# A change to a kernel

A Trainium2 kernel in raw Bass. Each change is traced through the code before it is run; then its result is given, and at the end why.

## The inputs

From the reference program:

~~~python
D_MODEL = 1024
BATCH = 1
SEQ = 256
DEPTH = 2
CHUNK = 64
Q_BLOCK = 128
HEAD_DIM = 64
NORM_EPS = 1e-6
NEG_INF = -1e30
MLA_HEADS = 6
MLA_NOPE = 64
MLA_ROPE = 32
MLA_V = 64
Q_LORA = 256
KV_LORA = 128
ROPE_THETA = 10000.0
SB_HEADS = 5
FOX_HEADS = 5
N_BRANCH = 3
PEER_HEADS = 8
N_KEYS = 128
N_EXPERTS = N_KEYS * N_KEYS
D_KEY = 256
HALF_KEY = D_KEY // 2
PEER_TOPK = 16
PEER_BLOCK = 128
SB_W = SB_HEADS * HEAD_DIM
FOX_W = FOX_HEADS * HEAD_DIM
MLA_OUT = MLA_HEADS * MLA_V
MLA_QK = MLA_NOPE + MLA_ROPE
IN_SPLITS = (Q_LORA, KV_LORA, MLA_ROPE, SB_W, SB_W, SB_W, FOX_W, FOX_W, FOX_W, FOX_HEADS, N_BRANCH * D_MODEL)
D_IN = sum(IN_SPLITS)
IN_OFFSETS = tuple(int(o) for o in np.cumsum(IN_SPLITS)[:-1])
kernel_name = 'hybrid_mla_stickbreak_fox_peer'
_drawn_inputs = setup_inputs
def setup_inputs(seed: int = 0) -> dict:
    key = jax.random.key(seed)
    ks = jax.random.split(key, 24)
    f32 = jnp.float32
    def w(k, shape, fan_in):
        return jax.random.normal(k, shape, f32) * (fan_in ** -0.5)
    def gain(k, shape):
        return 1.0 + 0.05 * jax.random.normal(k, shape, f32)
    L = DEPTH
    x = jax.random.normal(ks[0], (BATCH, SEQ, D_MODEL), f32)
    offs = jax.random.randint(ks[1], (BATCH, 1), 0, 64, dtype=jnp.int32) * CHUNK
    positions = (offs + jnp.arange(SEQ, dtype=jnp.int32)[None, :]).astype(jnp.int32)
    return {
        'x': x,
        'positions': positions,
        'norm1_g': gain(ks[2], (L, D_MODEL)),
        'w_in': w(ks[3], (L, D_MODEL, D_IN), D_MODEL),
        'mla_q_norm_g': gain(ks[4], (L, Q_LORA)),
        'w_uq': w(ks[5], (L, Q_LORA, MLA_HEADS * MLA_QK), Q_LORA),
        'mla_kv_norm_g': gain(ks[6], (L, KV_LORA)),
        'w_ukv': w(ks[7], (L, KV_LORA, MLA_HEADS * (MLA_NOPE + MLA_V)), KV_LORA),
        'fox_b_f': 3.0 + 1.0 * jax.random.normal(ks[8], (L, FOX_HEADS), f32),
        'w_o_mla': w(ks[9], (L, MLA_OUT, D_MODEL), MLA_OUT),
        'w_o_sb': w(ks[10], (L, SB_W, D_MODEL), SB_W),
        'w_o_fox': w(ks[11], (L, FOX_W, D_MODEL), FOX_W),
        'b_gate': 0.1 * jax.random.normal(ks[12], (L, N_BRANCH * D_MODEL), f32),
        'w_out': w(ks[13], (L, D_MODEL, D_MODEL), D_MODEL),
        'norm2_g': gain(ks[14], (L, D_MODEL)),
        'peer_w_q': w(ks[15], (L, D_MODEL, PEER_HEADS * D_KEY), D_MODEL),
        'peer_sub_keys': w(ks[16], (L, 2, N_KEYS, HALF_KEY), HALF_KEY),
        'peer_u': w(ks[17], (L, N_EXPERTS, D_MODEL), D_MODEL),
        'peer_v': w(ks[18], (L, N_EXPERTS, D_MODEL), PEER_HEADS),
        'final_norm_g': gain(ks[19], (D_MODEL,)),
    }
def setup_inputs(seed=0):
    import zlib
    import numpy as np
    out = dict(_drawn_inputs(seed))
    spreads = {}
    factors = {}
    for name, (base, spread) in spreads.items():
        noise = np.random.default_rng([zlib.crc32(name.encode()), seed]).standard_normal(out[name].shape)
        drawn = base * np.exp(spread * noise) if base else spread * noise
        out[name] = __import__('jax').numpy.asarray(drawn.astype(out[name].dtype))
    for name, factor in factors.items():
        out[name] = (out[name] * factor).astype(out[name].dtype)
    return out
~~~

## The kernel

This version passes the check below. Parts that the changes do not touch are left out, as marked.

~~~python
from contextlib import ExitStack
import numpy as np
import concourse.bass as bass
from concourse import mybir
F32 = mybir.dt.float32
F32R = mybir.dt.float32r
I32 = mybir.dt.int32
U32 = mybir.dt.uint32
ALU = mybir.AluOpType
ACT = mybir.ActivationFunctionType
AX = mybir.AxisListType
P = 128
D = 1024
KD = D // P
SEQ = 256
NT = SEQ // P
DEPTH = 2
CHUNK = 64
HD = 64
# ... lines 20 to 22 left out
MH, MNOPE, MROPE, MV = 6, 64, 32, 64
MQK = MNOPE + MROPE
QL, KVL = 256, 128
SH, FH = 5, 5
# ... lines 27 to 31 left out
NG = 3 * D // P
SCALE_A = float(MQK) ** -0.5
SCALE_H = float(HD) ** -0.5
# ... lines 35 to 38 left out
M_MLA, M_FOX, M_STRICT, M_TRIU, M_END = 0, 256, 512, 768, 1024
# ... lines 40 to 43 left out
JOBS = (
# ... lines 45 to 52 left out
       for br, (s, r) in enumerate((("w_o_mla", P), ("w_o_sb", 64), ("w_o_fox", 64)))]
# ... lines 54 to 56 left out
NJ = len(JOBS)
J_GATE = [j for j, x in enumerate(JOBS) if x[0] == "gate"]
J_WO = J_GATE[-1] + 1
J_WOUT = J_WO + 6
J_WQ = J_WOUT + 4
# ... lines 62 to 69 left out
GROUPS = [groups_of(j) for j in range(NJ)]
FIRST = [sum(len(g) for g in GROUPS[:j]) for j in range(NJ + 1)]
NBANK = 3
HEADS = (MH, SH, FH)
UNITS = [(br, qt) for br in range(3) for qt in range(NT)]
def pt_batches(u):
# ... lines 76 to 81 stand in the diff
def gb(l, n): return 2 * DEPTH * KD + l * NG + n
def gq(l, k): return 2 * DEPTH * KD + DEPTH * NG + 2 * l + k
def gkv(l): return 2 * DEPTH * KD + DEPTH * NG + 2 * DEPTH + l
NVEC = gkv(DEPTH)
NU = len(UNITS)
# ... lines 87 to 90 left out
PER_LAYER = {
    "masks": 16, "keys": 16,
    "whi": NJ, "wlo": NJ,
    "pj": FIRST[NJ],
    "ss": 2 * NT, "ms": 2, "rt": 2, "xn": 2,
    "xT": KD, "hhi": 2 * KD, "hlo": 2 * KD,
    "cms": 2, "crt": 1, "cn": 1, "cT": 1, "chi": 3, "clo": 3,
    "rope": 1, "mT": 6, "mTc": 6,
    "score": NU, "sfree": NU, "kz": 2,
    "ab": 2, "sb_w": 2, "ex": 2,
# ... lines 101 to 112 left out
def build(nc, t_in, out):
# ... lines 114 to 119 left out
    with ctx:
# ... lines 121 to 124 left out
        vecT = at("vecT", [P, 88], 25856)
        trig = at("trig", [P, NT, 2, 16], 26208)
        st = at("st", [P, 104], 26464)
        ident = cst[:, C_ID:C_ID + P]
# ... lines 129 to 131 left out
        lf = st[:, 62:72].rearrange("p (t h) -> p t h", t=NT)
        nlf = st[:, 72:82].rearrange("p (t h) -> p t h", t=NT)
        cumq = st[:, 82:92].rearrange("p (t h) -> p t h", t=NT)
# ... lines 135 to 170 left out
        A = at("A", [P, MH, SEQ], M0)
# ... lines 172 to 174 left out
        PT = at("PT", [P, 12, P], M0 + 12288)
# ... lines 176 to 180 left out
        gates = at("gates", [P, NG, SEQ], Q0)
# ... lines 182 to 197 left out
        y_hi = at("y_hi", [P, KD, SEQ], X0, F32R)
        y_lo = at("y_lo", [P, KD, SEQ], X0 + 8192, F32R)
        O0 = X0 + 31744
        o_hi = at("o_hi", [P, 3, 3, SEQ], O0, F32R)
        o_lo = at("o_lo", [P, 3, 3, SEQ], O0 + 9216, F32R)
        c_hi = at("c_hi", [P, 3, SEQ], O0, F32R)
        c_lo = at("c_lo", [P, 3, SEQ], O0 + 3072, F32R)
        pq = at("pq", [P, 2 * PH, SEQ], O0)
        masks = at("masks", [P, M_END], O0 + 18432)
# ... lines 207 to 211 left out
        turns = at("turns", [P, NT, 16], M0 + 832)
        half_s = at("half_s", [P, NT, 16], M0 + 960)
        gain_f = at("gain_f", [P, D], M0 + 1088)
        y_out = at("y_out", [P, NT, D], M0 + 8192)
# ... lines 216 to 222 stand in the diff
        s_bootT = sem("s_bootT")
        s_vecT = sem("s_vecT")
        s_ang = sem("s_ang")
        s_sin = sem("s_sin")
# ... lines 227 to 247 left out
            def had(self, name, i=0):
                if name == "land":
                    return self.l * total[i]
                if name == "free":
                    return self.l * ((FIRST[NJ] - i + NBANK - 1) // NBANK)
                return self.l * (16 * NK // 2 if name in ("landu", "landv") else PER_LAYER[name])
# ... lines 254 to 261 left out
        def _(sp):
# ... lines 263 to 270 left out
            sp.dma_start(st[:, 92:92 + DEPTH * FH], t_in["fox_b_f"].rearrange("l h -> (l h)").partition_broadcast(P)).then_inc(s_boot, 16)
            for l in range(DEPTH):
# ... lines 273 to 275 left out
                sp.dma_start(masks[:, :], t_in["consts"][:, C_END:C_END + M_END]).then_inc(s["masks"], 16)
                for j, (name, src, c0, w, kt, last, _) in enumerate(JOBS):
                    if j >= NRAW:
                        sp.wait_ge(s["wlo"], s.had("wlo") + j - NRAW + 1)
                    if name == "wq" and JOBS[j - 1][0] == "wout":
                        sp.wait_ge(s["ylo"], s.had("ylo") + KD)
# ... lines 282 to 286 left out
                sp.wait_ge(s["ylo"], s.had("ylo") + KD)
# ... lines 288 to 339 left out
        def _(act):
            count = [0]
            def link(ins):
                count[0] += 1
                ins.then_inc(s_act, 1)
                act.wait_ge(s_act, count[0])
            act.wait_ge(s_bootT, 1)
            act.activation(vecT[:, 0:NVEC], ps[:, 0, 0:NVEC], ACT.Copy).then_inc(s_vecT, 1)
            act.wait_ge(s_ang, 1)
            act.activation(trig[:, :, 1, :], ang[:, :, :], ACT.Sin).then_inc(s_sin, 1)
            act.activation(half_s[:, :, :], ang[:, :, :], ACT.Sin, scale=0.5).then_inc(s_sin, 1)
            for l in range(DEPTH):
                s = L[l]
                def split_hi(j):
                    act.wait_ge(s["land"][j % NRAW], s.had("land", j % NRAW) + landed[j])
                    if j >= 2:
                        act.wait_ge(s["pj"], s.had("pj") + FIRST[j - 1])
                    ps_ = parts(j)
                    for rows, k0, k1 in ps_:
                        ins = act.activation(chunk(wb_hi[j % 2], j)[0:rows, k0:k1, :],
                                             chunk(raw[j % NRAW], j)[0:rows, k0:k1, :], ACT.Copy)
                    ins.then_inc(s["whi"], 1)
                def evac(j, n):
# ... lines 363 to 365 left out
                    act.wait_ge(s["pj"], s.had("pj") + g + 1)
# ... lines 367 to 369 left out
                    elif name in ("qs", "qf"):
                        ins = act.activation(qT[0:rows, int(name == "qf"), n, :], src, ACT.Copy,
                                             scale=SCALE_H if name == "qs" else 1.0)
# ... lines 373 to 376 left out
                    ins.then_inc(s["free"][g % NBANK], 1)
                def evacuated(j):
                    for g in range(FIRST[j + 1] - NBANK, FIRST[j + 1]):
                        act.wait_ge(s["free"][g % NBANK], s.had("free", g % NBANK) + g // NBANK + 1)
                def norm_act(which, gain):
# ... lines 382 to 385 left out
                    if which == 1:
                        evacuated(J_WQ - 1)
# ... lines 388 to 390 left out
                    act.wait_ge(s["ms"], s.had("ms") + which + 1)
                    act.activation(rms[:, 0:NT], msq[:, 0:NT], ACT.Sqrt).then_inc(s["rt"], 1)
                    for k in range(KD):
                        if k % 2 == 0:
# ... lines 395 to 410 stand in the diff
                        ins.then_inc(s["ex"], 1)
                        return
                    act.wait_ge(s["pmax"], s.had("pmax") + (u + 1 if br == 0 else u - 1))
                    for h in range(H):
                        ins = act.activation(A[:, h, 0:N], A[:, h, 0:N], ACT.Exp, bias=nmx[:, h:h + 1],
# ... lines 416 to 436 stand in the diff
                        ins = act.activation(o_hi[0:64, br, 2, cols], ps_o[0:64, 2, :], ACT.Copy)
                    ins.then_inc(s["ohi"], 1)
                norm_act(0, g1)
                for j in range(3):
                    split_hi(j)
                evacuated(1)
# ... lines 443 to 449 left out
                split_hi(3)
# ... lines 451 to 453 left out
                for k in range(3):
                    c = gq(l, k) if k < 2 else gkv(l)
                    act.activation(c_hi[:, k, :], ps_norm[:, k, :], ACT.Copy, scale=vecT[:, c:c + 1]).then_inc(s["chi"], 1)
                split_hi(4)
                for n in range(3):
                    evac(3, n)
                split_hi(5)
                split_hi(6)
                split_hi(7)
                for n in range(6):
                    act.wait_ge(s["mT"], s.had("mT") + n + 1)
                    act.activation(mqk[0:MQK, n // 3, 2 * (n % 3):2 * (n % 3) + 2, :],
                                   ps_score[0:MQK, 2 * (n % 3):2 * (n % 3) + 2, :], ACT.Copy).then_inc(s["mTc"], 1)
                split_hi(8)
                for n in range(3):
                    evac(7, n)
                split_hi(9)
                for n in range(3):
                    evac(8, n)
                split_hi(10)
                act.wait_ge(s["fz"], s.had("fz") + 1)
# ... lines 475 to 489 stand in the diff
                        for n in range(4):
                            act.wait_ge(s["yacc"], s.had("yacc") + n + 1)
                            act.activation(y_hi[:, n, :], yacc[:, n, :], ACT.Copy).then_inc(s["yhi"], 1)
                split_hi(J_WOUT)
                for n in range(4):
                    act.wait_ge(s["yacc"], s.had("yacc") + 4 + n + 1)
                    act.activation(y_hi[:, 4 + n, :], yacc[:, n, :], ACT.Copy).then_inc(s["yhi"], 1)
                for j in range(J_WOUT + 1, J_WQ + 1):
                    split_hi(j)
# ... lines 499 to 501 left out
                for j in range(J_WQ, NJ):
                    if j + 1 < NJ:
                        split_hi(j + 1)
# ... lines 505 to 511 left out
                def selected(tt):
                    act.wait_ge(s["ge"], s.had("ge") + tt + 1)
                    act.activation(selv[:, :, :], selv[:, :, :], ACT.Exp).then_inc(s["gexp"], 1)
                def slots_in(tt):
                    act.wait_ge(s["slotT"], s.had("slotT") + tt + 1)
                    act.activation(slotT[:, :, tt * P:tt * P + P],
                                   ps[:, 2, 0:3 * P].rearrange("p (n t) -> p n t", n=3), ACT.Copy).then_inc(s["slotTc"], 1)
                def distances(g, i):
                    for t in range(4):
                        ins = act.activation(dist[i][:, t, :], iota, ACT.Abs, scale=-1.0,
                                             bias=slotT[:, 0, bass.ds(4 * g + t, 1)])
                    ins.then_inc(s["dist"], 1)
                def copy_a(g, i):
                    act.wait_ge(s["g"], s.had("g") + g + 1)
                    act.activation(G[:, bass.ds(4 * g, 4), :],
                                   ps[:, i, :].rearrange("p (t k) -> p t k", t=4), ACT.Copy).then_inc(s["gc"], 1)
                def copy_b(g, i):
                    act.wait_ge(s["gb"], s.had("gb") + g + 1)
                    act.activation(G[:, bass.ds(4 * g + P, 4), :],
                                   ps[:, 4 + i, :].rearrange("p (t k) -> p t k", t=4), ACT.Copy).then_inc(s["gcb"], 1)
                def first_keys(g, i, first=False, last=False):
# ... lines 533 to 539 left out
                    for t in range(4):
                        ins = act.activation(oh1[i][:, t, :], dist[i][:, t, :], ACT.Relu,
                                             scale=nweight[:, bass.ds(4 * g + t, 1)],
                                             bias=slotT[:, 2, bass.ds(4 * g + t, 1)])
# ... lines 544 to 549 left out
                act.activation(nweight[:, :], slotT[:, 2, 0:P], ACT.Copy, scale=-1.0).then_inc(s["nw"], 1)
# ... lines 551 to 604 left out
        def _(pe):
            pe.wait_ge(s_boot, 16 * 9)
            pe.transpose(ps[:, 0, 0:NVEC], vecs[0:NVEC, :], ident[0:NVEC, 0:NVEC]).then_inc(s_bootT, 1)
# ... lines 608 to 612 left out
            for l in range(DEPTH):
                s = L[l]
                def project(j, a_hi, a_lo, ready=None):
                    name, _, _, w, kt, last, tokens = JOBS[j]
                    pe.wait_ge(s["wlo"], s.had("wlo") + j + 1)
                    whi, wlo = chunk(wb_hi[j % 2], j), chunk(wb_lo[j % 2], j)
                    for n, (tt, c0, m) in enumerate(GROUPS[j]):
                        g = FIRST[j] + n
                        b = g % NBANK
                        if g >= NBANK:
                            pe.wait_ge(s["free"][b], s.had("free", b) + g // NBANK)
                        if ready is not None and n == 0 and not isinstance(ready, str):
                            pe.wait_ge(*ready)
                        for k in range(kt):
                            if ready == "norm1" and n == 0:
                                pe.wait_ge(s["hlo"], s.had("hlo") + k + 1)
                            if ready == "norm2" and n == 0:
                                pe.wait_ge(s["hlo"], s.had("hlo") + KD + k + 1)
                            r = P if k < kt - 1 else last
                            edge = dict(start=k == 0, stop=k == kt - 1)
                            if tokens:
                                t = slice(tt * P, tt * P + P)
                                mm = three(ps[:, b, 0:m], a_hi[:, k, t], a_lo[:, k, t],
                                           whi[:, k, c0:c0 + m], wlo[:, k, c0:c0 + m], **edge)
                            else:
                                mm = three(ps[0:m, b, 0:SEQ], whi[0:r, k, c0:c0 + m], wlo[0:r, k, c0:c0 + m],
                                           a_hi[0:r, k, :], a_lo[0:r, k, :], **edge)
                        mm.then_inc(s["pj"], 1)
                def norm_pe(which):
                    pe.wait_ge(s["xn"], s.had("xn") + which + 1)
                    for k in range(KD):
                        for tt in range(NT):
                            mm = pe.transpose(ps_norm[:, k, tt * P:tt * P + P], xn[:, tt, k * P:k * P + P], ident)
                        if k % 2:
                            mm.then_inc(s["xT"], 1)
                def scores(u):
                    br, qt = UNITS[u]
                    N = P * (qt + 1)
                    q = slice(qt * P, qt * P + P)
                    if u:
                        pe.wait_ge(s["sfree"], s.had("sfree") + u)
                    if u == 0:
                        pe.wait_ge(s["mTc"], s.had("mTc") + 6)
                    if u == NT:
                        pe.wait_ge(s["kz"], s.had("kz") + 2)
                    for h in range(HEADS[br]):
                        o = ps_score[:, h, 0:N]
                        if br == 0:
                            mm = pe.matmul(o, mqk[0:MQK, 0, h, q], mqk[0:MQK, 1, h, 0:N], start=True, stop=True)
                            continue
                        r = P if h < 4 else HD
                        mm = pe.matmul(o, qT[0:r, br - 1, h // 2, q], kT[0:r, br - 1, h, 0:N], start=True, stop=br == 1)
                        if br == 2:
                            mm = pe.matmul(o, nlf[:, 0, h:h + 1].to_broadcast([P, P]),
                                           masks[:, M_TRIU:M_TRIU + N], start=False, stop=qt == 0)
                            if qt == 1:
# ... lines 669 to 687 stand in the diff
                        for kt in range(qt + 1):
                            mm = pe.matmul(ps_o[r, h // 2, :], v[:, kt, h * HD:h * HD + HD],
                                           PT[:, h * (qt + 1) + kt, :], start=kt == 0, stop=kt == qt)
                    mm.then_inc(s["pv"], 1)
                norm_pe(0)
                project(0, h_hi, h_lo, "norm1")
                project(1, h_hi, h_lo)
                project(2, h_hi, h_lo)
                pe.wait_ge(s["cn"], s.had("cn") + 1)
                for k in range(3):
                    for tt in range(NT):
                        src = cq[:, tt, k * P:k * P + P] if k < 2 else ckv[:, tt, 0:KVL]
# ... lines 700 to 706 stand in the diff
                for n in range(6):
                    if n >= 3:
                        pe.wait_ge(s["mTc"], s.had("mTc") + n - 2)
                    for h in (2 * (n % 3), 2 * (n % 3) + 1):
                        for tt in range(NT):
                            src = q_tok[:, tt, h * MQK:h * MQK + MQK] if n < 3 else k_full[:, tt, h, :]
                            mm = pe.transpose(ps_score[0:MQK, h, tt * P:tt * P + P], src, ident)
                    mm.then_inc(s["mT"], 1)
# ... lines 715 to 736 stand in the diff
                    mm = pe.transpose(ps_o[:, i, :], keys[:, i, :], ident)
                mm.then_inc(s["keyT"], 1)
                for j in range(J_WQ, NJ):
                    project(j, h_hi, h_lo, "norm2" if j == J_WQ else None)
                pe.wait_ge(s["keyTc"], s.had("keyTc") + 1)
                for b in range(NBANK):
                    pe.wait_ge(s["free"][b], s.had("free", b) + (FIRST[NJ] - b + NBANK - 1) // NBANK)
                for tt in range(NT):
                    for b in range(4):
                        for i in range(4):
                            n = 4 * b + i
                            mm = pe.matmul(ps[:, 4 * tt + b, i * P:i * P + P], pq[:, n, tt * P:tt * P + P],
                                           keysT[:, n % 2, :], start=True, stop=True)
                        mm.then_inc(s["sc"], 1)
                def slots_out(tt):
# ... lines 752 to 756 left out
                    for n in range(3):
                        mm = pe.transpose(ps[:, 2, n * P:n * P + P], slots[:, n, :], ident)
                    mm.then_inc(s["slotT"], 1)
                def weights_a(g, i, reuse=True):
# ... lines 761 to 764 left out
                    for t in range(4):
                        mm = pe.matmul(ps[:, i, t * P:t * P + P], oh2[i][:, t, :], oh1[i][:, t, :],
                                       start=True, stop=True)
                    mm.then_inc(s["g"], 1)
                def weights_b(g, i, reuse=True):
# ... lines 770 to 773 left out
                    for t in range(4):
                        mm = pe.matmul(ps[:, 4 + i, t * P:t * P + P], oh2b[i % 2][:, t, :], oh1b[i % 2][:, t, :],
                                       start=True, stop=True)
                    mm.then_inc(s["gb"], 1)
# ... lines 778 to 793 left out
                def transpose_block(c, i, n):
                    pe.wait_ge(s["landu"][i], s.had("landu", i) + 16 * n + 16)
                    for k in range(KD):
                        mm = pe.transpose(ps_ut[:, k * P:k * P + P], u_raw[i][:, k * P:k * P + P], ident)
                    mm.then_inc(s["ut"], 1)
                def activations(c, i, first=False):
# ... lines 800 to 802 left out
                    for k in range(KD):
                        e = slice(k * P, k * P + P)
                        mm = three(ps[:, 2 + i, 0:SEQ], u_hi[i][:, e], u_lo[i][:, e], h_hi[:, k, :], h_lo[:, k, :],
                                   k == 0, k == KD - 1)
                    mm.then_inc(s["s"], 1)
                def combine(c, i, start=False, stop=False):
                    pe.wait_ge(s["wl"], s.had("wl") + c + 1)
                    for tt in range(NT):
# ... lines 811 to 815 left out
                        for hf in range(2):
                            o, d = ps[:, 4 + 2 * tt + hf, :], slice(512 * hf, 512 * hf + 512)
                            mm = pe.matmul(o, w_lo[i][:, t], v_hi[i][:, d], start=False, stop=stop)
# ... lines 819 to 845 left out
        def _(dve):
            count = [0]
            def link(ins):
                count[0] += 1
                ins.then_inc(s_dve, 1)
                dve.wait_ge(s_dve, count[0])
# ... lines 852 to 865 left out
            for l in range(DEPTH):
                s = L[l]
                def split_lo(j):
                    dve.wait_ge(s["whi"], s.had("whi") + j + 1)
                    for rows, k0, k1 in parts(j):
                        ins = dve.tensor_tensor(chunk(wb_lo[j % 2], j)[0:rows, k0:k1, :],
                                                chunk(raw[j % NRAW], j)[0:rows, k0:k1, :],
                                                chunk(wb_hi[j % 2], j)[0:rows, k0:k1, :].bitcast(F32), ALU.subtract)
                    ins.then_inc(s["wlo"], 1)
                def norm_dve(which, gain):
                    dve.wait_ge(s["ss"], s.had("ss") + NT * (which + 1))
                    dve.tensor_scalar(msq[:, 0:NT], ssq[:, 0:NT], 1.0 / D, EPS, ALU.mult, ALU.add).then_inc(s["ms"], 1)
# ... lines 878 to 882 left out
                    for k in range(KD):
                        if k % 2 == 0:
                            dve.wait_ge(s["hhi"], s.had("hhi") + which * KD + k + 2)
                        c = gain(l, k)
                        dve.scalar_tensor_tensor(out=h_lo[:, k, :], in0=ps_norm[:, k, :], scalar=vecT[:, c:c + 1],
                                                 in1=h_hi[:, k, :].bitcast(F32), op0=ALU.mult,
                                                 op1=ALU.subtract).then_inc(s["hlo"], 1)
                def group(j, n):
                    g = FIRST[j] + n
                    dve.wait_ge(s["pj"], s.had("pj") + g + 1)
                    return g % NBANK
                def evac_tokens(j, dst):
                    for n, (tt, c0, m) in enumerate(GROUPS[j]):
                        b = group(j, n)
                        w = min(m, dst.shape[-1])
                        ins = dve.tensor_copy(dst[:, tt, c0:c0 + w], ps[:, b, 0:w])
                        ins.then_inc(s["free"][b], 1)
                    return ins
# ... lines 901 to 913 stand in the diff
                    sin = trig[:, tt, 1, :].unsqueeze(1).to_broadcast([P, heads, w])
                    r = [rope_t[:, n, 0:heads, :] for n in range(4)]
                    dve.tensor_tensor(r[0], src[:, :, 0:w], cos, ALU.mult)
                    dve.tensor_tensor(r[1], src[:, :, w:2 * w], sin, ALU.mult)
# ... lines 918 to 920 left out
                    link(dve.tensor_tensor(dst[:, :, w:2 * w], r[2], r[3], ALU.add))
                def softmax_dve(u, part):
                    br, qt = UNITS[u]
                    H, N = HEADS[br], P * (qt + 1)
                    m0 = P * (1 - qt)
                    Au, Bu, Cu = (t[:, 0:H, 0:N] for t in (A, B, C))
                    zu = ps_score[:, 0:H, 0:N]
                    if br == 1:
                        strict = masks[:, M_STRICT + m0:M_STRICT + 2 * P].unsqueeze(1).to_broadcast([P, H, N])
                        if part == 0:
                            dve.wait_ge(s["ab"], s.had("ab") + qt + 1)
                            link(dve.scalar_tensor_tensor(out=Bu, in0=zu, scalar=0.0, in1=Au, op0=ALU.max, op1=ALU.add))
                            link(dve.tensor_tensor(Cu, Bu, strict, ALU.mult))
                            for h in range(H):
                                dve.tensor_tensor_scan(A[:, h, 0:N], C[:, h, 0:N], C[:, h, 0:N], 0.0, ALU.add, ALU.max)
                            ins = dve.tensor_tensor(Bu, zu, Bu, ALU.subtract)
                            ins.then_inc(s["sfree"], 1)
                            dve.wait_ge(s["sfree"], s.had("sfree") + u + 1)
                            dve.tensor_tensor(Bu, Bu, Au, ALU.add)
                            dve.tensor_scalar(ntot[:, 0:H], A[:, 0:H, N - 1], -1.0, None, ALU.mult).then_inc(s["sb_w"], 1)
                        else:
                            dve.wait_ge(s["ex"], s.had("ex") + qt + 1)
                            dve.tensor_tensor(Au, Au, strict, ALU.mult).then_inc(s["probs"], 1)
                        return
                    base_ = M_MLA if br == 0 else M_FOX
                    allow = masks[:, base_ + m0:base_ + 2 * P]
                    if part == 0:
                        dve.wait_ge(s["score"], s.had("score") + u + 1)
                        if u:
                            dve.wait_ge(s["pt"], s.had("pt") + PT0[u])
                        if br == 0:
                            ins = dve.tensor_tensor(Au, zu, allow.unsqueeze(1).to_broadcast([P, H, N]), ALU.add)
                        else:
                            for h in range(H):
                                ins = dve.scalar_tensor_tensor(out=A[:, h, 0:N], in0=ps_score[:, h, 0:N],
                                                               scalar=cumq[:, qt, h:h + 1], in1=allow,
                                                               op0=ALU.add, op1=ALU.add)
                        ins.then_inc(s["sfree"], 1)
                        dve.wait_ge(s["sfree"], s.had("sfree") + u + 1)
                        link(dve.tensor_reduce(mx[:, 0:H], Au, AX.X, ALU.max))
                        dve.tensor_scalar(nmx[:, 0:H], mx[:, 0:H], -(SCALE_A if br == 0 else SCALE_H), None,
                                          ALU.mult).then_inc(s["pmax"], 1)
                    else:
                        dve.wait_ge(s["pexp"], s.had("pexp") + (u + 1 if br == 0 else u - 1))
                        link(dve.reciprocal(rsum[:, 0:H], esum[:, 0:H]))
                        dve.tensor_tensor(Au, Au, rsum[:, 0:H].unsqueeze(2).to_broadcast([P, H, N]),
                                          ALU.mult).then_inc(s["probs"], 1)
                def pv_dve(u):
                    br, qt = UNITS[u]
# ... lines 970 to 975 left out
                    ins.then_inc(s["olo"], 1)
# ... lines 977 to 984 left out
                dve.tensor_scalar(msq[:, 1:4:2], ssq[:, 1:4:2], 1.0 / KVL, EPS, ALU.mult, ALU.add).then_inc(s["cms"], 1)
# ... lines 986 to 994 left out
                for k in range(3):
                    c = gq(l, k) if k < 2 else gkv(l)
                    dve.scalar_tensor_tensor(out=c_lo[:, k, :], in0=ps_norm[:, k, :], scalar=vecT[:, c:c + 1],
                                             in1=c_hi[:, k, :].bitcast(F32), op0=ALU.mult,
                                             op1=ALU.subtract).then_inc(s["clo"], 1)
# ... lines 1000 to 1002 left out
                for n, (tt, c0, m) in enumerate(GROUPS[5]):
                    b = group(5, n)
                    h0 = c0 // (MNOPE + MV)
                    src = ps[:, b, 0:m].rearrange("p (h e) -> p h e", h=3)
# ... lines 1007 to 1009 left out
                    ins.then_inc(s["free"][b], 1)
                split_lo(6)
                split_lo(7)
# ... lines 1013 to 1017 left out
                    ins = dve.tensor_copy(k_full[:, tt, :, MNOPE:], kr.to_broadcast([P, MH, MROPE]))
                ins.then_inc(s["rope"], 1)
                evac_tokens(6, v_s)
                split_lo(8)
# ... lines 1022 to 1057 stand in the diff
                            if br == 0:
                                dve.tensor_tensor(yacc[:, n, :], ps[:, b, 0:SEQ], gt, ALU.mult).then_inc(s["free"][b], 1)
                                continue
                            ins = dve.tensor_tensor(ytmp[:, n % 2, :], ps[:, b, 0:SEQ], gt, ALU.mult)
                            ins.then_inc(s["free"][b], 1)
                            g = FIRST[j] + n
                            dve.wait_ge(s["free"][b], s.had("free", b) + g // NBANK + 1)
                            ins = dve.tensor_tensor(yacc[:, n, :], yacc[:, n, :], ytmp[:, n % 2, :], ALU.add)
                            if br == 2:
                                ins.then_inc(s["yacc"], 1)
                    for n in range(4):
                        dve.wait_ge(s["yhi"], s.had("yhi") + 4 * hf + n + 1)
# ... lines 1070 to 1082 stand in the diff
                for tt in range(NT):
                    lists = [sc[:, tt, n * NK:n * NK + NK] for n in range(16)]
                    dve.wait_ge(s["scc"], s.had("scc") + tt + 1)
                    def top16(arrays, vals, idx):
                        for n, a in enumerate(arrays):
                            ins = dve.max(vals[:, n, 0:8], a)
                        link(ins)
                        for n, a in enumerate(arrays):
                            dve.max_index(idx[:, n, 0:8], vals[:, n, 0:8], a)
                        for n, a in enumerate(arrays):
                            ins = dve.match_replace(a, vals[:, n, 0:8], a, LOWEST)
                        link(ins)
                        for n, a in enumerate(arrays):
                            ins = dve.max(vals[:, n, 8:16], a)
                        link(ins)
                        for n, a in enumerate(arrays):
# ... lines 1099 to 1155 left out
                def one_hot(g, i, reuse=True):
                    if reuse:
                        dve.wait_ge(s["gb"], s.had("gb") + g - 1)
# ... lines 1159 to 1241 left out
~~~

## The check

Each version is built for the chip and then run in the instruction-level simulator with its race detector on. The run must end, and the outputs must be finite and agree with the reference within bounds. A version can fail by a data race, a semaphore race, a deadlock, NaN or inf, wrong values, a read of memory that it has not written, or a refusal by the build. The simulator fills memory that was never written with NaN and refuses most reads of bytes that still belong to an earlier tile.

## Change 1, to the kernel above

~~~diff
--- before.py
+++ after.py
@@ -76,6 +76,8 @@
     br, qt = UNITS[u]
     blocks = [(h, kt) for h in range(HEADS[br]) for kt in range(qt + 1)]
     return [blocks[n:n + 4] for n in range(0, len(blocks), 4)]
+def pt_bank(u, n):
+    return 6 + n % 2
 PT0 = [sum(len(pt_batches(v)) for v in range(u)) for u in range(len(UNITS) + 1)]
 def g1(l, k): return l * KD + k
 def g2(l, k): return (DEPTH + l) * KD + k
@@ -216,7 +218,6 @@
         ps = ctx.enter_context(nc.psum_tensor("ps", [P, 8, 512], F32))
         ps_score = ps[:, 3:6, :].rearrange("p b (h k) -> p (b h) k", k=SEQ)
         ps_norm = ps[:, 3:7, :].rearrange("p b (h k) -> p (b h) k", k=SEQ)
-        ps_pt = ps[:, 6, :]
         ps_o = ps[:, 7, :].rearrange("p (h k) -> p h k", k=P)
         ps_ut = ps[:, 0:2, :].rearrange("p b n -> p (b n)")
         s_boot = sem("s_boot")
@@ -395,16 +396,29 @@
                             act.wait_ge(s["xT"], s.had("xT") + (which * KD + k) // 2 + 1)
                         act.activation(h_hi[:, k, :], ps_norm[:, k, :], ACT.Copy,
                                        scale=vecT[:, gain(l, k):gain(l, k) + 1]).then_inc(s["hhi"], 1)
-                def softmax_act(u):
+                def evac_gates(j):
+                    for n in range(2):
+                        g = FIRST[j] + n
+                        k = 2 * (j - J_GATE[0]) + n
+                        c = gb(l, k)
+                        act.wait_ge(s["pj"], s.had("pj") + g + 1)
+                        act.activation(gates[:, k, :], ps[:, g % NBANK, 0:SEQ], ACT.Identity,
+                                       bias=vecT[:, c:c + 1]).then_inc(s["free"][g % NBANK], 1)
+                def stick_act(u):
+                    br, qt = UNITS[u]
+                    H, N = HEADS[br], P * (qt + 1)
+                    if br != 1:
+                        return
+                    act.wait_ge(s["score"], s.had("score") + u + 1)
+                    act.wait_ge(s["pt"], s.had("pt") + PT0[u])
+                    z = ps_score[:, 0:H, 0:N]
+                    link(act.activation(A[:, 0:H, 0:N], z, ACT.Abs))
+                    link(act.activation(A[:, 0:H, 0:N], A[:, 0:H, 0:N], ACT.Exp, scale=-1.0))
+                    act.activation(A[:, 0:H, 0:N], A[:, 0:H, 0:N], ACT.Ln, bias=1.0).then_inc(s["ab"], 1)
+                def exp_act(u):
                     br, qt = UNITS[u]
                     H, N = HEADS[br], P * (qt + 1)
                     if br == 1:
-                        act.wait_ge(s["score"], s.had("score") + u + 1)
-                        act.wait_ge(s["pt"], s.had("pt") + PT0[u])
-                        z = ps_score[:, 0:H, 0:N]
-                        link(act.activation(A[:, 0:H, 0:N], z, ACT.Abs))
-                        link(act.activation(A[:, 0:H, 0:N], A[:, 0:H, 0:N], ACT.Exp, scale=-1.0))
-                        act.activation(A[:, 0:H, 0:N], A[:, 0:H, 0:N], ACT.Ln, bias=1.0).then_inc(s["ab"], 1)
                         act.wait_ge(s["sb_w"], s.had("sb_w") + qt + 1)
                         for h in range(H):
                             ins = act.activation(A[:, h, 0:N], B[:, h, 0:N], ACT.Exp, bias=ntot[:, h:h + 1])
@@ -416,21 +430,22 @@
                                              scale=SCALE_A if br == 0 else SCALE_H,
                                              accum_out=esum[:, h:h + 1])
                     ins.then_inc(s["pexp"], 1)
-                def pv_act(u):
-                    br, qt = UNITS[u]
-                    H = HEADS[br]
+                def copy_probs(u):
                     if u:
                         act.wait_ge(s["pv"], s.had("pv") + u)
                     at_ = 0
                     for n, batch in enumerate(pt_batches(u)):
                         act.wait_ge(s["pt"], s.had("pt") + PT0[u] + n + 1)
                         m = len(batch)
-                        act.activation(PT[:, at_:at_ + m, :], ps_pt[:, 0:m * P].rearrange("p (m k) -> p m k", k=P),
+                        act.activation(PT[:, at_:at_ + m, :],
+                                       ps[:, pt_bank(u, n), 0:m * P].rearrange("p (m k) -> p m k", k=P),
                                        ACT.Copy).then_inc(s["ptc"], 1)
                         at_ += m
+                def pv_act(u):
+                    br, qt = UNITS[u]
                     act.wait_ge(s["pv"], s.had("pv") + u + 1)
                     cols = slice(qt * P, (qt + 1) * P)
-                    if H % 2 == 0:
+                    if HEADS[br] % 2 == 0:
                         ins = act.activation(o_hi[:, br, :, cols], ps_o[:, 0:3, :], ACT.Copy)
                     else:
                         act.activation(o_hi[:, br, 0:2, cols], ps_o[:, 0:2, :], ACT.Copy)
@@ -475,15 +490,24 @@
                 act.activation(lf[:, :, :], nlf[:, :, :], ACT.Exp, scale=1.0).then_inc(s["fe"], 1)
                 act.wait_ge(s["fe"], s.had("fe") + 1)
                 act.activation(lf[:, :, :], lf[:, :, :], ACT.Ln, bias=1.0).then_inc(s["fe"], 1)
-                for u in range(len(UNITS)):
-                    split_hi(10 + 2 * u + 1)
-                    softmax_act(u)
-                    split_hi(10 + 2 * u + 2)
-                    pv_act(u)
-                evacuated(J_WO - 1)
-                for br in range(3):
-                    act.activation(gates[:, 8 * br:8 * br + 8, :], gates[:, 8 * br:8 * br + 8, :],
-                                   ACT.Sigmoid).then_inc(s["sig"], 1)
+                for u in range(NU):
+                    exp_act(u)
+                    split_hi(11 + 2 * u)
+                    evac_gates(10 + 2 * u)
+                    split_hi(12 + 2 * u)
+                    copy_probs(u)
+                    if u + 1 < NU:
+                        stick_act(u + 1)
+                    evac_gates(11 + 2 * u)
+                    if u + 1 == NU:
+                        evacuated(J_WO - 1)
+                        for br in range(3):
+                            act.activation(gates[:, 8 * br:8 * br + 8, :], gates[:, 8 * br:8 * br + 8, :],
+                                           ACT.Sigmoid).then_inc(s["sig"], 1)
+                            if br == 0:
+                                pv_act(u)
+                    else:
+                        pv_act(u)
                 for j in range(J_WO + 1, J_WO + 6):
                     split_hi(j)
                     if j == J_WO + 3:
@@ -669,19 +693,22 @@
                                 mm = pe.matmul(ps_score[:, h, P:N], nlf[:, 1, h:h + 1].to_broadcast([P, P]),
                                                masks[:, M_TRIU:M_TRIU + P], start=False, stop=True)
                     mm.then_inc(s["score"], 1)
+                def transpose_probs(u):
+                    pe.wait_ge(s["probs"], s.had("probs") + u + 1)
+                    if u:
+                        pe.wait_ge(s["olo"], s.had("olo") + u)
+                    else:
+                        pe.wait_ge(s["cumc"], s.had("cumc") + 1)
+                    for n, batch in enumerate(pt_batches(u)):
+                        if PT0[u] + n > 1:
+                            pe.wait_ge(s["ptc"], s.had("ptc") + PT0[u] + n - 1)
+                        for i, (h, kt) in enumerate(batch):
+                            mm = pe.transpose(ps[:, pt_bank(u, n), i * P:i * P + P], A[:, h, kt * P:kt * P + P], ident)
+                        mm.then_inc(s["pt"], 1)
                 def pv(u):
                     br, qt = UNITS[u]
                     H = HEADS[br]
-                    pe.wait_ge(s["probs"], s.had("probs") + u + 1)
-                    for n, batch in enumerate(pt_batches(u)):
-                        if PT0[u] + n:
-                            pe.wait_ge(s["ptc"], s.had("ptc") + PT0[u] + n)
-                        for i, (h, kt) in enumerate(batch):
-                            mm = pe.transpose(ps_pt[:, i * P:i * P + P], A[:, h, kt * P:kt * P + P], ident)
-                        mm.then_inc(s["pt"], 1)
                     pe.wait_ge(s["ptc"], s.had("ptc") + PT0[u + 1])
-                    if u:
-                        pe.wait_ge(s["olo"], s.had("olo") + u)
                     v = (v_m, v_s, v_f)[br]
                     for h in range(H):
                         r = slice(64 * (h % 2), 64 * (h % 2) + 64)
@@ -700,7 +727,7 @@
                         mm = pe.transpose(ps_norm[:, k, tt * P:tt * P + P], src, ident)
                 mm.then_inc(s["cT"], 1)
                 project(3, h_hi, h_lo)
-                project(4, c_hi, c_lo, (s["clo"], 3))
+                project(4, c_hi, c_lo, (s["clo"], s.had("clo") + 3))
                 project(5, c_hi[:, 2:3, :], c_lo[:, 2:3, :])
                 project(6, h_hi, h_lo)
                 pe.wait_ge(s["rope"], s.had("rope") + 1)
@@ -715,22 +742,26 @@
                 for j in range(7, 10):
                     project(j, h_hi, h_lo)
                 pe.wait_ge(s["masks"], s.had("masks") + 16)
-                pe.wait_ge(s["lf"], s.had("lf") + 1)
-                pe.matmul(ps[:, 7, 0:FH], masks[:, M_TRIU:M_TRIU + P], lf[:, 0, :], start=True, stop=True)
-                pe.matmul(ps[:, 7, 8:8 + FH], masks[:, M_TRIU + P:M_TRIU + 2 * P], lf[:, 0, :], start=True, stop=False)
-                pe.matmul(ps[:, 7, 8:8 + FH], masks[:, M_TRIU:M_TRIU + P], lf[:, 1, :], start=False,
-                          stop=True).then_inc(s["cum"], 1)
-                pe.wait_ge(s["cumc"], s.had("cumc") + 1)
-                for u in range(len(UNITS)):
-                    scores(u)
+                scores(0)
+                for u in range(NU):
                     project(10 + 2 * u, h_hi, h_lo)
+                    if u == 0:
+                        pe.wait_ge(s["lf"], s.had("lf") + 1)
+                        pe.matmul(ps[:, 7, 0:FH], masks[:, M_TRIU:M_TRIU + P], lf[:, 0, :], start=True, stop=True)
+                        pe.matmul(ps[:, 7, 8:8 + FH], masks[:, M_TRIU + P:M_TRIU + 2 * P], lf[:, 0, :], start=True,
+                                  stop=False)
+                        pe.matmul(ps[:, 7, 8:8 + FH], masks[:, M_TRIU:M_TRIU + P], lf[:, 1, :], start=False,
+                                  stop=True).then_inc(s["cum"], 1)
+                    transpose_probs(u)
+                    if u + 1 < NU:
+                        scores(u + 1)
                     project(11 + 2 * u, h_hi, h_lo)
                     pv(u)
                 for j in range(J_WO, J_WO + 6):
                     br = (j - J_WO) % 3
-                    project(j, o_hi[:, br], o_lo[:, br], (s["olo"], 6))
+                    project(j, o_hi[:, br], o_lo[:, br], (s["olo"], s.had("olo") + NU))
                 for j in range(J_WOUT, J_WOUT + 4):
-                    project(j, y_hi, y_lo, (s["ylo"], KD))
+                    project(j, y_hi, y_lo, (s["ylo"], s.had("ylo") + KD))
                 norm_pe(1)
                 pe.wait_ge(s["keys"], s.had("keys") + 16)
                 for i in range(2):
@@ -901,13 +932,6 @@
                 def written(j):
                     for g in range(max(FIRST[j], FIRST[j + 1] - NBANK), FIRST[j + 1]):
                         dve.wait_ge(s["free"][g % NBANK], s.had("free", g % NBANK) + g // NBANK + 1)
-                def evac_gates(j):
-                    for n in range(2):
-                        b = group(j, n)
-                        k = 2 * (j - J_GATE[0]) + n
-                        c = gb(l, k)
-                        dve.tensor_scalar(gates[:, k, :], ps[:, b, 0:SEQ], vecT[:, c:c + 1], None,
-                                          ALU.add).then_inc(s["free"][b], 1)
                 def rotate(src, dst, tt, heads):
                     w = MROPE // 2
                     cos = trig[:, tt, 0, :].unsqueeze(1).to_broadcast([P, heads, w])
@@ -1022,36 +1046,37 @@
                 split_lo(9)
                 evac_tokens(9, v_f)
                 written(9)
-                split_lo(10)
                 f = v_f[:, :, W3:W3 + FH]
                 link(dve.tensor_tensor(f, f, bf[:, l, :].unsqueeze(1).to_broadcast([P, NT, FH]), ALU.add))
                 link(dve.tensor_scalar(nlf[:, :, :], f, -1.0, None, ALU.mult))
                 dve.tensor_tensor(nlf[:, :, :], nlf[:, :, :], f, ALU.min).then_inc(s["fz"], 1)
+                split_lo(10)
+                dve.wait_ge(s["masks"], s.had("masks") + 16)
+                softmax_dve(0, 0)
                 dve.wait_ge(s["fe"], s.had("fe") + 2)
                 link(dve.scalar_tensor_tensor(out=lf[:, :, :], in0=f, scalar=0.0, in1=lf[:, :, :], op0=ALU.min,
                                               op1=ALU.subtract))
                 link(dve.tensor_scalar(nlf[:, :, :], lf[:, :, :], -1.0 / SCALE_H, None, ALU.mult))
                 dve.tensor_scalar(lf[:, :, :], lf[:, :, :], 1.0 / SCALE_H, None, ALU.mult).then_inc(s["lf"], 1)
-                dve.wait_ge(s["cum"], s.had("cum") + 1)
-                dve.tensor_copy(cumq[:, :, :], ps[:, 7, 0:16].rearrange("p (t h) -> p t h", t=NT)[:, :, 0:FH])\
-                   .then_inc(s["cumc"], 1)
-                dve.wait_ge(s["masks"], s.had("masks") + 16)
-                for u in range(len(UNITS)):
-                    split_lo(10 + 2 * u + 1)
-                    softmax_dve(u, 0)
-                    evac_gates(10 + 2 * u)
+                for u in range(NU):
                     softmax_dve(u, 1)
-                    evac_gates(11 + 2 * u)
-                    split_lo(10 + 2 * u + 2)
+                    if u == 0:
+                        dve.wait_ge(s["cum"], s.had("cum") + 1)
+                        dve.tensor_copy(cumq[:, :, :], ps[:, 7, 0:16].rearrange("p (t h) -> p t h", t=NT)[:, :, 0:FH])\
+                           .then_inc(s["cumc"], 1)
+                        dve.wait_ge(s["cumc"], s.had("cumc") + 1)
+                    split_lo(11 + 2 * u)
+                    split_lo(12 + 2 * u)
+                    if u + 1 < NU:
+                        softmax_dve(u + 1, 0)
                     pv_dve(u)
                 for hf in range(2):
                     for br in range(3):
                         j = J_WO + 3 * hf + br
-                        if j > J_WO:
-                            split_lo(j)
+                        split_lo(j + 1)
                         dve.wait_ge(s["sig"], s.had("sig") + br + 1)
                         if hf == 1 and br == 0:
-                            dve.wait_ge(s["yhi"], s.had("yhi") + 4)
+                            dve.wait_ge(s["ylo"], s.had("ylo") + 4)
                         for n in range(4):
                             b = group(j, n)
                             gt = gates[:, 8 * br + 4 * hf + n, :]
@@ -1070,13 +1095,12 @@
                         dve.tensor_tensor(y_lo[:, 4 * hf + n, :], yacc[:, n, :],
                                           y_hi[:, 4 * hf + n, :].bitcast(F32), ALU.subtract).then_inc(s["ylo"], 1)
                 for j in range(J_WOUT, J_WOUT + 4):
-                    split_lo(j)
+                    split_lo(j + 1)
                     c0 = 256 * (j - J_WOUT)
                     for n in range(NT):
                         b = group(j, n)
                         xs = x[:, n, c0:c0 + 256]
                         dve.tensor_tensor(xs, xs, ps[:, b, 0:256], ALU.add).then_inc(s["free"][b], 1)
-                split_lo(J_WQ)
                 norm_dve(1, g2)
                 for j in range(J_WQ + 1, NJ):
                     split_lo(j)
~~~

### Trace

1. The diff in order.
- `pt_bank` gives bank 6 or 7; `ps_pt` is gone.
- ACT: `evac_gates` arrives from DVE (banks 0-2, `gates`, `free`). Softmax splits into `stick_act` and `exp_act`, and `pv_act` into `copy_probs` and `pv_act`.
- The ACT loop is reordered, with the sigmoids inside the last trip.
- PE: `transpose_probs` leaves `pv`, `scores(u + 1)` is issued ahead, and the cum matmuls move after `project(10)`.
- The `clo`, `olo` and `ylo` targets gain `s.had`.
- DVE: `softmax_dve(u + 1, 0)` runs before `pv_dve(u)`, `split_lo` runs one job ahead, and the `yhi` wait becomes `ylo`.

2. Batches per unit: heads 6, 5, 5 and qt 0, 1 give blocks 6, 12, 5, 10, 5, 10. Batches are 2, 3, 2, 3, 2, 3, so PT0 = 0, 2, 5, 7, 10, 12, 15. The bank follows the local n, while the wait is `ptc >= PT0[u] + n - 1`. Can a unit with three batches leave bank 6 uncopied when the next unit starts in bank 6? For u=2, n=0, the wait asks only for 4 of 5. But `pv(1)` earlier on PE waited for `ptc >= PT0[2]` = 5. For n=2 in u=1 the target is 3, so batch 2, the previous one in bank 6, is copied. The last trip u=5, n=2 asks for 13, and batch 12 is its n=0. Closed.

3. Bank 7 is also `ps_o` and the cum result. Unit 0, n=1 writes it after `pe.wait_ge(s["cumc"], ...)`, so the DVE copy to `cumq` has finished. `pv(u)` writes it after all copies are done (`ptc >= PT0[u + 1]`). The next `transpose_probs` waits `olo >= u`. DVE's read is therefore finished. The wait on `ohi` inside `pv_dve` is in left-out lines that the diff does not alter. The `start` flags clear a bank's bits: the cum group at columns 8-12 opens and continues with no other start between, and the pv groups run one after another.

4. Is ACT reading one bank while PE writes the other a conflict? The Trainium skill's PSUM page limits collisions to the same bank and quadrant, and 6 and 7 differ. `scores(u+1)` writes banks 3-5 after `sfree >= u + 1`. For the stick units `sfree` comes after `ab`, hence after the ACT `Abs` read.

5. Buffer A. DVE's `softmax_dve(u+1, 0)` waits `pt >= PT0[u+1]` for br 0 and 2; for br 1 `stick_act` has the same wait and DVE waits `ab`. So transposes of the old A are finished. PT: `copy_probs` waits `pv >= u`. `nmx` is rewritten after `pexp` was waited, and `esum` is overwritten only after the linked reciprocal. `ntot` and B for u=3 come after the `ex` wait of u=2. The address of C is left out; whether it shares bytes with PT cannot be told.

6. Deadlock, first trip. ACT: `split_hi(10)`, `fz`, two `fe`, `exp_act(0)`. DVE: `fz` incremented, `split_lo(10)`, `softmax_dve(0,0)` on score 1. PE issues `scores(0)` before `project(10)`, needing only `mTc` 6 and masks. DVE then gives `lf`, waits `pexp` 1, gives `probs`, waits `cum`. PE reaches cum after `project(10)`, whose banks ACT's job 8 and DVE's job 9 evacuations freed. ACT `evac_gates(10)` and `split_hi(12)` follow, so `split_lo(12)` passes. PE transposes, runs `scores(1)` on `sfree` 1, then `project(11)` with wlo 12. ACT copies two batches, evacuates job 11 and reaches `pv_act(0)`. DVE meets score 2 and pt 2, then `pv_dve(0)`. No cycle.

7. Middle trip u=1: `scores(2)` needs `sfree` 2, already given. ACT copies three batches, then `stick_act(2)` meets score 3 and pt 5, and gives `ab` 1; DVE continues to `sb_w` 1 and `pv_dve(1)`. `exp_act(2)` meets `sb_w` 1. For u=4, `pmax` target u-1 = 3 follows the two MLA increments.

8. Last trip u=5: `split_hi(22)` is J_WO. `evacuated(21)` covers the final count of all three banks, hence every gate write. Sigmoid 0 precedes `pv_act(5)`, which needs only PE's `pv(5)`. DVE's `split_lo(23)` needs `split_hi(23)`, issued after the sigmoids. All reachable.

9. `evac_gates` on ACT: `Identity` with a `[P,1]` SBUF bias and PSUM source is legal, and computes the same sum. Could increments of `free` from two engines be mixed up? PE writes group g only after group g-3 was freed, so the increments of one bank are ordered. What else lives at Q0 is left out, but the `pj` wait for job 10 follows `scores(0)` and the q/k transposes.

10. Lookahead: at j=22..27 DVE splits 23..28. `split_hi(j+1)` waits for job j-1, which DVE (for job 21, ACT) has already evacuated. `split_hi(25)` comes before ACT's wait on `yacc`, so `split_lo(25)` at br=2 passes. `split_hi(28)` precedes the second `yacc` waits. In the W_out loop 29..32 are split, each once; `norm_dve` then follows. The wb slots alternate, and `split_hi` guards reuse.

11. `yacc` reuse: `ylo >= 4` follows four subtractions, each after its `yhi`, so both readers are finished. Layer 1 targets: clo 3+3, ylo 8+8; olo counts six per layer, one per `pv_dve`. They are reachable and stricter than before.

12. `cumq` is read first at u=4, after DVE's own `cumc` wait; `nlf` is read by `scores(4)` after PE's `lf` wait.

13. No fault follows from the printed lines. The riskiest new access is the transpose into bank 7 beside `ps_o`, closed by the `olo`, `cumc` and `ptc` waits. What remains is aliasing in unseen address lines. The forecast is a pass.

Verdict before the run: it passes the check (chance of passing: 83 in 100).

### Result

The version passed the check.

## Why change 1 passed

A near version failed with a data race:

~~~text
RaceCondition: Single-core race (core 0)
READ(y_hi_130) without proper synchronization with prior op WRITE(y_hi_130) which is Activation instruction #1232, but this READ is only synchronized with Activation instructions through #1231.
Prior Instruction I-2118 : ACT Activation wait:S[s_yacc]>=13 out=[dt.float32r@y_hi_130_set+1024:[[2048, 128], [1, 256]]] in=[dt.float32@yacc_120_set:[[1024, 128], [1, 256]], 0, 1, 0] func=ActivationFunctionType.Copy  update:S[s_yhi]++1
[cut]
~~~

From that version to this one:

~~~diff
--- before.py
+++ after.py
@@ -728,5 +728,5 @@
                 mm.then_inc(s["cT"], 1)
                 project(3, h_hi, h_lo)
-                project(4, c_hi, c_lo, (s["clo"], 3))
+                project(4, c_hi, c_lo, (s["clo"], s.had("clo") + 3))
                 project(5, c_hi[:, 2:3, :], c_lo[:, 2:3, :])
                 project(6, h_hi, h_lo)
@@ -760,7 +760,7 @@
                 for j in range(J_WO, J_WO + 6):
                     br = (j - J_WO) % 3
-                    project(j, o_hi[:, br], o_lo[:, br], (s["olo"], 6))
+                    project(j, o_hi[:, br], o_lo[:, br], (s["olo"], s.had("olo") + NU))
                 for j in range(J_WOUT, J_WOUT + 4):
-                    project(j, y_hi, y_lo, (s["ylo"], KD))
+                    project(j, y_hi, y_lo, (s["ylo"], s.had("ylo") + KD))
                 norm_pe(1)
                 pe.wait_ge(s["keys"], s.had("keys") + 16)
~~~

The easiest place to break is `project(j, y_hi, y_lo, ...)` in layer 1. `ylo` rises by 8 a layer, so the near version's target of `KD` = 8 is already met by layer 0. Its message gives `s_yacc` >= 13 and offset 1024: the layer 1 write of `y_hi[:, 4, :]`. The reader is not named; PE's first W_out product is likely, since DVE's `yhi` wait carries `s.had`. "Only synchronized ... through #1231" fits PE's `wlo` wait. That wait reaches ACT only as far as `split_hi(J_WOUT)`, which stands just before this copy.

In the kernel before change 1 the same stale target stood. There `split_lo(j)` for J_WOUT came after DVE's `yhi` waits and `y_lo` subtractions, so the `wlo` wait also covered `y_hi`. Change 1 issues `split_lo(j + 1)` at J_WO + 5, ahead of the second half's `yhi` waits, and that cover goes. The line `(s["ylo"], s.had("ylo") + KD)` replaces it: 16 in layer 1, reached only after all eight subtractions, each behind its `yhi` wait.

The deciding rule, that a met count must imply this layer's write, comes from the code and the message. The `clo` and `olo` targets changed too, but the message shows no fault in them.

The trace in hindsight. The forecast was right, but the trace closed the real risk only in part. Step 11 decided it, finding "clo 3+3, ylo 8+8" reachable and "stricter than before". It did not say that 8 is stale in layer 1, nor that the lookahead in step 10 moved `split_lo(28)` ahead of the second `yhi` waits, removing the cover. Step 13 named bank 7 as the riskiest access instead. Steps 3, 5 and 9 left the `ohi` wait, C's address and the neighbours of Q0 to left-out lines; the pass shows no fault there in the simulator. On a chip: not run.

To carry over. When a change moves a producer's step ahead of other waits in a layered loop, check which consumer waits relied on it for cover, and recompute each consumer's cumulative target for the second layer.
